# Extra TensorE matmuls after the cross-partition sum of squares in the shared norm routine

A Trainium2 kernel in raw Bass, reviewed for correctness before it was run.

## The reference

~~~python
import jax, jax.numpy as jnp
from jax import lax
import numpy as np
import math
D_MODEL = 1024
BATCH = 1
SEQ = 512
DEPTH = 1
CHUNK = 64
EPS = 1e-6
GMLP_BLOCK = 128
GMLP_GROUPS = 4
GMLP_GROUP_DIM = 128
GMLP_WIDTH = GMLP_GROUPS * GMLP_GROUP_DIM
HG_HEADS = 8
HG_DK = 128
HG_DV = D_MODEL // HG_HEADS
HG_WIDTH = HG_HEADS * HG_DK
HG_VWIDTH = HG_HEADS * HG_DV
N_BRANCH = 2
D_FF = 4 * D_MODEL
IN_SPLITS = (GMLP_WIDTH, GMLP_WIDTH, HG_WIDTH, HG_WIDTH, HG_VWIDTH, HG_VWIDTH, D_MODEL, D_MODEL)
IN_COLS = sum(IN_SPLITS)
def rmsnorm(x, g):
    xf = x.astype(jnp.float32)
    y = xf * lax.rsqrt(jnp.mean(xf * xf, axis=-1, keepdims=True) + EPS)
    return (y * g.astype(jnp.float32)).astype(x.dtype)
def layernorm(x, g, b):
    xf = x.astype(jnp.float32)
    mu = jnp.mean(xf, axis=-1, keepdims=True)
    xc = xf - mu
    y = xc * lax.rsqrt(jnp.mean(xc * xc, axis=-1, keepdims=True) + EPS)
    return (y * g.astype(jnp.float32) + b.astype(jnp.float32)).astype(x.dtype)
def chunk_causal_mask(n):
    c = jnp.arange(n) // CHUNK
    return c[None, :] <= c[:, None]
def gmlp_branch(zu, zv, ln_g, ln_b, w_s, b_s):
    B, S, _ = zu.shape
    nb = S // GMLP_BLOCK
    u = jax.nn.gelu(zu, approximate=False)
    v = layernorm(jax.nn.gelu(zv, approximate=False), ln_g, ln_b)
    v = v.reshape(B, nb, GMLP_BLOCK, GMLP_GROUPS, GMLP_GROUP_DIM)
    w = jnp.where(chunk_causal_mask(GMLP_BLOCK)[None], w_s, 0).astype(v.dtype)
    mixed = jnp.einsum('gqp,bnpgc->bnqgc', w, v) + b_s.T.astype(v.dtype)[None, None, :, :, None]
    return u * mixed.reshape(B, S, GMLP_WIDTH)
def hgrn2_lower_bounds(lb_param):
    p = jax.nn.softmax(lb_param.astype(jnp.float32), axis=0)
    return jnp.cumsum(p, axis=0) - p[0]
def hgrn2_chunkwise(q, k, v, log_f):
    B, S, H, DK = q.shape
    DV = v.shape[-1]
    nc = S // CHUNK
    def to_chunks(t):
        return t.reshape(B, nc, CHUNK, H, t.shape[-1]).transpose(1, 0, 3, 2, 4)
    tri = jnp.tril(jnp.ones((CHUNK, CHUNK), dtype=bool))[:, :, None]
    def step(state, inp):
        qb, kb, vb, gb = inp
        cum = jnp.cumsum(gb, axis=2)
        o_inter = jnp.einsum('bhtk,bhkv->bhtv', qb * jnp.exp(cum), state)
        rel = cum[:, :, :, None, :] - cum[:, :, None, :, :]
        decay = jnp.exp(jnp.where(tri, rel, -jnp.inf))
        scores = jnp.einsum('bhtk,bhsk,bhtsk->bhts', qb, kb, decay)
        o_intra = jnp.einsum('bhts,bhsv->bhtv', scores, vb)
        last = cum[:, :, -1:, :]
        k_dec = kb * jnp.exp(last - cum)
        state = state * jnp.exp(last[:, :, 0, :])[..., None] + jnp.einsum('bhsk,bhsv->bhkv', k_dec, vb)
        return state, o_inter + o_intra
    state0 = jnp.zeros((B, H, DK, DV), jnp.float32)
    _, out = lax.scan(step, state0, (to_chunks(q), to_chunks(k), to_chunks(v), to_chunks(log_f)))
    return out.transpose(1, 0, 3, 2, 4).reshape(B, S, H, DV)
def hgrn2_branch(zq, zf, zi, zo, lb, layer_idx, norm_g):
    B, S, _ = zq.shape
    dt = zq.dtype
    zf32 = zf.astype(jnp.float32)
    if layer_idx == 0:
        log_f = jax.nn.log_sigmoid(zf32)
        k = jax.nn.sigmoid(-zf32)
    else:
        f = lb[None, None, :] + (1.0 - lb[None, None, :]) * jax.nn.sigmoid(zf32)
        log_f = jnp.log(f)
        k = 1.0 - f
    q = jax.nn.silu(zq.astype(jnp.float32))
    heads = lambda t, d: t.reshape(B, S, HG_HEADS, d)
    o = hgrn2_chunkwise(heads(q, HG_DK), heads(k, HG_DK),
                        heads(zi.astype(jnp.float32), HG_DV), heads(log_f, HG_DK))
    o = rmsnorm(o, norm_g) * jax.nn.silu(heads(zo.astype(jnp.float32), HG_DV))
    return o.reshape(B, S, HG_VWIDTH).astype(dt)
def first_inputs(seed: int = 0) -> dict:
    key = jax.random.key(seed)
    ks = jax.random.split(key, 16)
    n = jax.random.normal
    f32 = jnp.float32
    return {
        "x": n(ks[0], (BATCH, SEQ, D_MODEL), f32),
        "w_in": n(ks[1], (DEPTH, D_MODEL, IN_COLS), f32) * D_MODEL ** -0.5,
        "gmlp_ln_g": 1.0 + 0.05 * n(ks[2], (DEPTH, GMLP_WIDTH), f32),
        "gmlp_ln_b": 0.02 * n(ks[3], (DEPTH, GMLP_WIDTH), f32),
        "gmlp_ws": n(ks[4], (DEPTH, GMLP_GROUPS, GMLP_BLOCK, GMLP_BLOCK), f32) * GMLP_BLOCK ** -0.5,
        "gmlp_bs": 1.0 + 0.05 * n(ks[5], (DEPTH, GMLP_GROUPS, GMLP_BLOCK), f32),
        "w_up_a": n(ks[6], (DEPTH, GMLP_WIDTH, D_MODEL), f32) * GMLP_WIDTH ** -0.5,
        "hg_lb": 0.5 * n(ks[7], (DEPTH, HG_WIDTH), f32),
        "hg_norm_g": 1.0 + 0.05 * n(ks[8], (DEPTH, HG_DV), f32),
        "w_up_b": n(ks[9], (DEPTH, HG_VWIDTH, D_MODEL), f32) * HG_VWIDTH ** -0.5,
        "w_out": n(ks[10], (DEPTH, D_MODEL, D_MODEL), f32) * D_MODEL ** -0.5,
        "norm_mix": 1.0 + 0.05 * n(ks[11], (DEPTH, D_MODEL), f32),
        "norm_ffn": 1.0 + 0.05 * n(ks[12], (DEPTH, D_MODEL), f32),
        "w_ff1": n(ks[13], (DEPTH, D_MODEL, D_FF), f32) * D_MODEL ** -0.5,
        "w_ff2": n(ks[14], (DEPTH, D_FF, D_MODEL), f32) * (0.5 * D_FF ** -0.5),
        "final_norm": 1.0 + 0.05 * n(ks[15], (D_MODEL,), f32),
    }
def first_block(x, w_in, gmlp_ln_g, gmlp_ln_b, gmlp_ws, gmlp_bs, w_up_a, hg_lb, hg_norm_g,
              w_up_b, w_out, norm_mix, norm_ffn, w_ff1, w_ff2, final_norm):
    split_points = [int(s) for s in np.cumsum(IN_SPLITS)[:-1]]
    lower_bounds = hgrn2_lower_bounds(hg_lb)
    for l in range(DEPTH):
        h = rmsnorm(x, norm_mix[l])
        proj = h @ w_in[l]
        zu, zv, zq, zf, zi, zo, g_a, g_b = jnp.split(proj, split_points, axis=-1)
        y_a = gmlp_branch(zu, zv, gmlp_ln_g[l], gmlp_ln_b[l], gmlp_ws[l], gmlp_bs[l]) @ w_up_a[l]
        y_b = hgrn2_branch(zq, zf, zi, zo, lower_bounds[l], l, hg_norm_g[l]) @ w_up_b[l]
        mix = jax.nn.sigmoid(g_a) * y_a + jax.nn.sigmoid(g_b) * y_b
        x = x + mix @ w_out[l]
        h = rmsnorm(x, norm_ffn[l])
        x = x + jnp.square(jax.nn.relu(h @ w_ff1[l])) @ w_ff2[l]
    return rmsnorm(x, final_norm)
DEPTH_2 = 2
N_EVEN = (DEPTH_2 + 1) // 2
N_ODD = DEPTH_2 // 2
D_FF_2 = 2816
N_MOD = 9
ATT_HEADS = 4
ATT_QK_DIM = 64
ATT_V_DIM = 2 * ATT_QK_DIM
QK_COLS = ATT_HEADS * 2 * ATT_QK_DIM
ATT_WIDTH = ATT_HEADS * ATT_V_DIM
Q_BLOCK = 128
POOL_WINDOWS = (2, 4, 8, 16)
POOL_GROUPS = len(POOL_WINDOWS)
POOL_WIDTH = D_MODEL // 2
POOL_GROUP_DIM = POOL_WIDTH // POOL_GROUPS
AB_IN_WIDTH = 2 * QK_COLS + ATT_WIDTH + POOL_WIDTH
MIX_WIDTH = ATT_WIDTH + POOL_WIDTH
CONV_WIDTH = D_MODEL
CONV_K = 3
def rmsnorm_2(x, g):
    xf = x.astype(jnp.float32)
    y = xf * lax.rsqrt(jnp.mean(xf * xf, axis=-1, keepdims=True) + EPS)
    return (y * g.astype(jnp.float32)).astype(x.dtype)
def modulated_norm(x, g, shift, scale):
    return rmsnorm_2(x, g) * (1 + scale) + shift
def swiglu(h, wg, wu, wd):
    return (jax.nn.silu(h @ wg) * (h @ wu)) @ wd
def diff_attention(q1, q2, k1, k2, v, lam):
    b, h, s, _ = q1.shape
    nb = s // Q_BLOCK
    scale = ATT_QK_DIM ** -0.5
    kpos = jnp.arange(s)
    def blocks(q):
        return q.reshape(b, h, nb, Q_BLOCK, q.shape[-1]).transpose(2, 0, 1, 3, 4)
    def one_block(args):
        qa, qb, i = args
        qpos = i * Q_BLOCK + jnp.arange(Q_BLOCK)
        mask = kpos[None, :] <= qpos[:, None]
        def probs(q, k):
            sc = jnp.einsum('bhqd,bhkd->bhqk', q, k).astype(jnp.float32) * scale
            sc = jnp.where(mask, sc, -jnp.inf)
            return jax.nn.softmax(sc, axis=-1)
        w = probs(qa, k1) - lam * probs(qb, k2)
        return jnp.einsum('bhqk,bhkd->bhqd', w.astype(v.dtype), v)
    out = lax.map(one_block, (blocks(q1), blocks(q2), jnp.arange(nb)))
    return out.transpose(1, 2, 0, 3, 4).reshape(b, h, s, v.shape[-1])
def multiscale_pool(u, pool_w, pool_scale):
    b, s, _ = u.shape
    uf = u.astype(jnp.float32).reshape(b, s, POOL_GROUPS, POOL_GROUP_DIM)
    cs = jnp.cumsum(uf, axis=1)
    t = jnp.arange(s)
    outs = []
    for g, w in enumerate(POOL_WINDOWS):
        csg = cs[:, :, g]
        lagged = jnp.pad(csg, ((0, 0), (w, 0), (0, 0)))[:, :s]
        cnt = jnp.minimum(t + 1, w).astype(jnp.float32)[None, :, None]
        outs.append((csg - lagged) / cnt - uf[:, :, g])
    d = jnp.stack(outs, axis=2)
    y = jnp.einsum('bsgc,gcd->bsgd', d, pool_w.astype(jnp.float32))
    y = y.reshape(b, s, POOL_WIDTH) * pool_scale.astype(jnp.float32)
    return y.astype(u.dtype)
def attn_pool_mixer(h, layer_idx, w_in, qk_g, lq1, lk1, lq2, lk2, subln_g, pool_w, pool_scale, w_out):
    b, s, _ = h.shape
    proj = h @ w_in
    q, k, v, u = jnp.split(proj, [QK_COLS, 2 * QK_COLS, 2 * QK_COLS + ATT_WIDTH], axis=-1)
    q = rmsnorm_2(q.reshape(b, s, ATT_HEADS, 2, ATT_QK_DIM), qk_g[0]).transpose(0, 2, 3, 1, 4)
    k = rmsnorm_2(k.reshape(b, s, ATT_HEADS, 2, ATT_QK_DIM), qk_g[1]).transpose(0, 2, 3, 1, 4)
    v = v.reshape(b, s, ATT_HEADS, ATT_V_DIM).transpose(0, 2, 1, 3)
    lam_init = 0.8 - 0.6 * math.exp(-0.3 * layer_idx)
    f32 = jnp.float32
    lam = (jnp.exp(jnp.sum(lq1.astype(f32) * lk1.astype(f32)))
           - jnp.exp(jnp.sum(lq2.astype(f32) * lk2.astype(f32))) + lam_init)
    o = diff_attention(q[:, :, 0], q[:, :, 1], k[:, :, 0], k[:, :, 1], v, lam)
    o = rmsnorm_2(o, subln_g) * (1 - lam_init)
    o = o.transpose(0, 2, 1, 3).reshape(b, s, ATT_WIDTH)
    p = multiscale_pool(u, pool_w, pool_scale)
    return jnp.concatenate([o, p], axis=-1) @ w_out
def short_conv_mixer(h, w_in, conv_w, w_out):
    b_gate, c_gate, xin = jnp.split(h @ w_in, 3, axis=-1)
    v = c_gate * xin
    s = v.shape[1]
    vp = jnp.pad(v, ((0, 0), (CONV_K - 1, 0), (0, 0)))
    y = conv_w[0] * vp[:, 0:s]
    for j in range(1, CONV_K):
        y = y + conv_w[j] * vp[:, j:j + s]
    return (b_gate * y) @ w_out
def second_inputs(seed: int = 0) -> dict:
    key = jax.random.key(seed)
    ks = jax.random.split(key, 24)
    f32 = jnp.float32
    def nrm(k, shape, scale):
        return jax.random.normal(k, shape, f32) * scale
    D = D_MODEL
    return {
        "x": nrm(ks[0], (BATCH, SEQ, D), 1.0),
        "c": nrm(ks[1], (BATCH, D), 1.0),
        "norm_g": 1.0 + nrm(ks[2], (DEPTH_2, 3, D), 0.05),
        "w_ada": nrm(ks[3], (DEPTH_2, D, N_MOD * D), D ** -0.5),
        "b_ada": nrm(ks[4], (DEPTH_2, N_MOD * D), 0.02),
        "ffn_wg": nrm(ks[5], (DEPTH_2, 2, D, D_FF_2), D ** -0.5),
        "ffn_wu": nrm(ks[6], (DEPTH_2, 2, D, D_FF_2), D ** -0.5),
        "ffn_wd": nrm(ks[7], (DEPTH_2, 2, D_FF_2, D), D_FF_2 ** -0.5),
        "w_in_ab": nrm(ks[8], (N_EVEN, D, AB_IN_WIDTH), D ** -0.5),
        "qk_norm_g": 1.0 + nrm(ks[9], (N_EVEN, 2, ATT_QK_DIM), 0.05),
        "lambda_q1": nrm(ks[10], (N_EVEN, ATT_QK_DIM), 0.1),
        "lambda_k1": nrm(ks[11], (N_EVEN, ATT_QK_DIM), 0.1),
        "lambda_q2": nrm(ks[12], (N_EVEN, ATT_QK_DIM), 0.1),
        "lambda_k2": nrm(ks[13], (N_EVEN, ATT_QK_DIM), 0.1),
        "subln_g": 1.0 + nrm(ks[14], (N_EVEN, ATT_V_DIM), 0.05),
        "pool_w": nrm(ks[15], (N_EVEN, POOL_GROUPS, POOL_GROUP_DIM, POOL_GROUP_DIM), POOL_GROUP_DIM ** -0.5),
        "pool_scale": 1.0 + nrm(ks[16], (N_EVEN, POOL_WIDTH), 0.1),
        "w_out_ab": nrm(ks[17], (N_EVEN, MIX_WIDTH, D), MIX_WIDTH ** -0.5),
        "w_in_c": nrm(ks[18], (N_ODD, D, 3 * CONV_WIDTH), D ** -0.5),
        "conv_w": nrm(ks[19], (N_ODD, CONV_K, CONV_WIDTH), CONV_K ** -0.5),
        "w_out_c": nrm(ks[20], (N_ODD, CONV_WIDTH, D), CONV_WIDTH ** -0.5),
    }
def second_block(x, c, norm_g, w_ada, b_ada, ffn_wg, ffn_wu, ffn_wd, w_in_ab, qk_norm_g,
              lambda_q1, lambda_k1, lambda_q2, lambda_k2, subln_g, pool_w, pool_scale,
              w_out_ab, w_in_c, conv_w, w_out_c):
    b = x.shape[0]
    c_act = jax.nn.silu(c)
    for l in range(DEPTH_2):
        mod = (c_act @ w_ada[l] + b_ada[l]).reshape(b, N_MOD, 1, D_MODEL)
        sh1, sc1, g1, sh2, sc2, g2, sh3, sc3, g3 = [mod[:, i] for i in range(N_MOD)]
        h = modulated_norm(x, norm_g[l, 0], sh1, sc1)
        x = x + 0.5 * g1 * swiglu(h, ffn_wg[l, 0], ffn_wu[l, 0], ffn_wd[l, 0])
        h = modulated_norm(x, norm_g[l, 1], sh2, sc2)
        if l % 2 == 0:
            e = l // 2
            m = attn_pool_mixer(h, l, w_in_ab[e], qk_norm_g[e], lambda_q1[e], lambda_k1[e],
                                lambda_q2[e], lambda_k2[e], subln_g[e], pool_w[e],
                                pool_scale[e], w_out_ab[e])
        else:
            o = l // 2
            m = short_conv_mixer(h, w_in_c[o], conv_w[o], w_out_c[o])
        x = x + g2 * m
        h = modulated_norm(x, norm_g[l, 2], sh3, sc3)
        x = x + 0.5 * g3 * swiglu(h, ffn_wg[l, 1], ffn_wu[l, 1], ffn_wd[l, 1])
    return x
def setup_inputs(seed=0):
    out = dict(first_inputs(seed))
    for name, value in second_inputs(seed + 1).items():
        if name != "x":
            out[name + "_2"] = value
    return out
def reference(
    x, w_in, gmlp_ln_g, gmlp_ln_b, gmlp_ws, gmlp_bs, w_up_a, hg_lb, hg_norm_g, w_up_b, w_out,
    norm_mix, norm_ffn, w_ff1, w_ff2, final_norm, c_2, norm_g_2, w_ada_2, b_ada_2, ffn_wg_2,
    ffn_wu_2, ffn_wd_2, w_in_ab_2, qk_norm_g_2, lambda_q1_2, lambda_k1_2, lambda_q2_2,
    lambda_k2_2, subln_g_2, pool_w_2, pool_scale_2, w_out_ab_2, w_in_c_2, conv_w_2, w_out_c_2,
):
    x = first_block(
        x, w_in, gmlp_ln_g, gmlp_ln_b, gmlp_ws, gmlp_bs, w_up_a, hg_lb, hg_norm_g, w_up_b,
        w_out, norm_mix, norm_ffn, w_ff1, w_ff2, final_norm,
    )
    return second_block(
        x, c_2, norm_g_2, w_ada_2, b_ada_2, ffn_wg_2, ffn_wu_2, ffn_wd_2, w_in_ab_2,
        qk_norm_g_2, lambda_q1_2, lambda_k1_2, lambda_q2_2, lambda_k2_2, subln_g_2, pool_w_2,
        pool_scale_2, w_out_ab_2, w_in_c_2, conv_w_2, w_out_c_2,
    )
_drawn_inputs = setup_inputs
def setup_inputs(seed=0):
    import zlib
    import numpy as np
    out = dict(_drawn_inputs(seed))
    spreads = {}
    factors = {'gmlp_ln_g': 2.988,
     'gmlp_ln_b': 7.623,
     'hg_norm_g': 2.676,
     'qk_norm_g_2': 8.0,
     'lambda_q1_2': 64.0,
     'lambda_k1_2': 200.0,
     'lambda_q2_2': 4.299,
     'lambda_k2_2': 2.82,
     'subln_g_2': 2.913}
    for name, (base, spread) in spreads.items():
        noise = np.random.default_rng([zlib.crc32(name.encode()), seed]).standard_normal(out[name].shape)
        drawn = base * np.exp(spread * noise) if base else spread * noise
        out[name] = __import__('jax').numpy.asarray(drawn.astype(out[name].dtype))
    for name, factor in factors.items():
        out[name] = (out[name] * factor).astype(out[name].dtype)
    return out
~~~

## The kernel before

This version passed the check below.

Parts that the change does not touch are left out, as marked.

~~~python
from contextlib import ExitStack
import concourse.bass as bass
from concourse import mybir
F32 = mybir.dt.float32
F32R = mybir.dt.float32r
I32 = mybir.dt.int32
U8 = mybir.dt.uint8
ALU = mybir.AluOpType
ACT = mybir.ActivationFunctionType
AX = mybir.AxisListType
ds = bass.ds
P = 128
EPS = 1e-6
class Steps:
    def __init__(self, sem, names, reps=1, base=0):
        self.sem, self.names, self.base, self.per = sem, list(names), base, len(names)
        assert len(set(self.names)) == self.per
        self.end = base + reps * self.per
        self.place = {n: k for k, n in enumerate(self.names)}
        self.cursor = 0
    def one(self, name):
        assert self.names[self.cursor % self.per] == name, (name, self.names[self.cursor % self.per])
# ... lines 23 to 37 left out
):
    _, S, D = x.shape
    DK = D // P
    NT = S // P
    PAN = 2 * P
    UNIT = DK * PAN
    GW = gmlp_ln_g.shape[1]
    FF = w_ff1.shape[2]
    FFG = FF // D
    FF2 = ffn_wg_2.shape[3]
    PAIRS = D // PAN
    HALVES = [64, 32, 16, 8, 4, 2, 1]
    LV = len(HALVES)
    MODS = w_ada_2.shape[2] // P
    AQ = w_ada_2.shape[2] // FFG
    AC = AQ // P
    LAM_INIT = 0.8 - 0.6 * 1.0
    WIN = (2, 4, 8, 16)
    ZU, ZV = 0, GW
    ZQ, ZF, ZI, ZO, GA, GB = (2 * GW + k * D for k in range(6))
    U_HG = 0
    U_GM = U_HG + 4 * PAIRS
    U_MIX = U_GM + 4
    U_OUT = U_MIX + 4 * PAIRS
    U_FF = U_OUT + 4
    u = U_FF + 8 * FFG
    GROUPS = []
# ... lines 65 to 68 left out
    U_FFN = {}
    U_AB = U_ABO = U_C = U_CO = 0
# ... lines 71 to 80 left out
    U_END = u
    assert U_END % 2 == 0
    ctx = ExitStack()
    with ctx:
# ... lines 85 to 93 left out
        def sem(name):
            return ctx.enter_context(nc.semaphore(name))
# ... lines 96 to 102 left out
        stats = sb("stats", [P, 2, S], F32)
        ssq, rstd = stats[:, 0, :], stats[:, 1, :]
        nt = sb("nt", [P, 2, S], F32)
        ev = sb("ev", [P, 2, 2 * S], F32)
        hid = sb("hid", [P, 2 * S], F32)
        ones = sb("ones", [P, P], F32)
        half_ones = sb("half_ones", [P, P], F32)
        ident = sb("ident", [P, P], F32)
# ... lines 111 to 125 left out
        KB = 1024
# ... lines 127 to 181 left out
        po = ctx.enter_context(nc.psum_tensor("po", [P, 2, 2, S], F32))
        pm = ctx.enter_context(nc.psum_tensor("pm", [P, 4, S], F32))
# ... lines 184 to 215 left out
        NORMS = ["mix", "ffn", "final", "00", "01", "02", "10", "11", "12"]
# ... lines 217 to 250 left out
        gm_dve = Steps(s_g_dve, ["wz"] + [f"bn{t}" for t in range(NT)] + [f"ag{t}" for t in range(NT)]
                       + [f"{n}{t}" for t in range(NT) for n in ("n", "g", "b")]
                       + [f"{n}{g}" for g in range(4) for n in ("mb", "mu", "dl")])
        gm_pe = Steps(s_g_pe, ["ws", "mix"])
        mix_act = Steps(s_m_act, ["mh"], reps=PAIRS)
        mix_dve = Steps(s_m_dve, ["m", "ml"], reps=PAIRS, base=1)
# ... lines 257 to 272 left out
        TILES = [(h, i) for h in range(4) for i in range(NT)]
        N_T = len(TILES)
        tile = [f"{h}{i}" for h, i in TILES]
        FILL = [(3, 2), (3, 2), (3, 3), (3, 2), (3, 2), (3, 3), (3, 2), (3, 2), (3, 3),
# ... lines 277 to 322 left out
        C_MIX, C_FFN, C_FINAL, C_NG, C_CONV, C_PS, C_C, C_SUB, C_HG, C_QG = 0, 8, 16, 24, 72, 96, 100, 108, 109, 110
        def norm_cols(name):
            plain = {"mix": C_MIX, "ffn": C_FFN, "final": C_FINAL}
            if name in plain:
                return cols[:, plain[name]:plain[name] + DK], zero8[:, :]
            l, j = int(name[0]), int(name[1])
            return mgain[:, 3 * l + j, :], mod[:, l, 3 * j * DK:(3 * j + 1) * DK]
        AHEAD = [8, 12, 17, 22, 27, 32, 37, 42, 51, 55, 59]
# ... lines 331 to 337 left out
        def wait_x(eng, name, k):
            if name == "mix":
                eng.wait_ge(s_pre_dve, pre_dve.after(f"x{k}"))
            elif name == "00":
# ... lines 342 to 396 left out
                    load(k % 2, at(g, 16, 2 * (U_FF + 4 + k) - 2),
                         wf2[ds(g, 1), :, :, k * PAN:(k + 1) * PAN].rearrange("g p k n -> p (g k) n"))
            def ffn(l, j):
                vg, vu = view(ffn_wg_2[l, j]), view(ffn_wu_2[l, j])
                r0 = 0
                for g, n in enumerate(GROUPS):
                    u0 = U_FFN[l, j, g]
                    with sp.Fori(0, n // 2) as i:
                        load(0, at(i, 4, 2 * u0 - 2), vg[:, :, ds(i * PAN + r0, PAN)])
                        load(1, at(i, 4, 2 * u0), vu[:, :, ds(i * PAN + r0, PAN)])
                    square(ffn_wd_2[l, j, r0:r0 + n * P, :], u0 + n)
                    r0 += n * P
            ffn(0, 0)
            wab = view(w_in_ab_2[0])
            wqk = wab[:, :, 0:8 * P].rearrange("p k (two m) -> p k two m", two=2)
            def load_heads(slot, un, h):
                sp.wait_ge(lo_done, 2 * un - 2)
                dst = w_raw[:, slot, :].rearrange("p (k two n) -> p k two n", k=DK, two=2)
                sp.dma_start(dst[:, :, 0, :], wqk[:, :, 0, h * P:(h + 1) * P]).then_inc(query_landed[slot], 16)
                sp.dma_start(dst[:, :, 1, :], wqk[:, :, 1, h * P:(h + 1) * P]).then_inc(raw_landed[slot], 16)
            load(0, 2 * U_AB - 2, wab[:, :, 6 * PAN:7 * PAN])
            load(1, 2 * (U_AB + 1) - 2, wab[:, :, 7 * PAN:8 * PAN])
            load_heads(0, U_AB + 2, 0)
            load_heads(1, U_AB + 3, 1)
            load(0, 2 * (U_AB + 4) - 2, wab[:, :, 4 * PAN:5 * PAN])
            load_heads(1, U_AB + 5, 2)
            load(0, 2 * (U_AB + 6) - 2, wab[:, :, 5 * PAN:6 * PAN])
            load_heads(1, U_AB + 7, 3)
            square(w_out_ab_2[0], U_ABO)
            ffn(0, 1)
            ffn(1, 0)
            wc = view(w_in_c_2[0])
            with sp.Fori(1, PAIRS // 2 + 1) as i:
                for m in range(6):
                    o = (D, 2 * D, 0)[m % 3] + (m // 3) * PAN
                    load(m % 2, at(i, 12, 2 * (U_C + m - 6) - 2), wc[:, :, ds(i * 2 * PAN + (o - 2 * PAN), PAN)])
            square(w_out_c_2[0], U_CO)
            ffn(1, 1)
            for t in range(NT):
                sp.wait_ge(s_o_dve, out_dve.after(f"c{t}"))
                sp.dma_start(out[0, t * P:(t + 1) * P, :], ev[:, t % 2, :]).then_inc(stored[t % 2], 16)
            for s in range(2):
                sp.wait_ge(stored[s], 8 * NT)
        @block.gpsimd
        def _(pool):
            pool.memset(ones[:, :], 1.0).then_inc(consts_ready, 1)
            pool.memset(half_ones[:, :], 0.0).then_inc(consts_ready, 1)
            pool.memset(ident[:, :], 0.0).then_inc(consts_ready, 1)
            pool.memset(causal[:, :], 0.0).then_inc(consts_ready, 1)
            pool.wait_ge(consts_ready, 4)
            pool.affine_select(out=ident[:, :], in_=ident[:, :], compare_op=ALU.not_equal, fill=1.0, base=0,
                               pattern=[[-1, P]], channel_multiplier=1).then_inc(consts_ready, 1)
            pool.affine_select(out=causal[:, :], in_=causal[:, :], compare_op=ALU.is_ge, fill=-1e30, base=0,
                               pattern=[[-1, P]], channel_multiplier=1).then_inc(consts_ready, 1)
            for h in range(2):
                pool.wait_ge(consts_ready, 6 + h)
                pool.memset(half_ones[64 * h:64 * h + 64, 64 * h:64 * h + 64], 1.0).then_inc(consts_ready, 1)
            pool.wait_ge(consts_ready, 8)
            pool.iota(xor_i[:, :], pattern=[[0, P]], base=0, channel_multiplier=1).then_inc(consts_ready, 1)
            pool.iota(col_i[:, :], pattern=[[1, P]], base=0, channel_multiplier=0).then_inc(consts_ready, 1)
            pool.iota(dif_i[:, :], pattern=[[1, P]], base=0, channel_multiplier=-1).then_inc(consts_ready, 1)
            pool.memset(zero8[:, :], 0.0).then_inc(consts_ready, 1)
            pool.memset(eps_col[:, :], EPS).then_inc(consts_ready, 1)
            pool.memset(one_col[:, :], 1.0).then_inc(consts_ready, 1)
            for o in range(2 * FFG * DK):
                l, g, k = o // (FFG * DK), o // DK % FFG, o % DK
                if o == 0:
                    pool.wait_ge(chunk_done, 2 * U_OUT)
                elif o >= 2:
                    pool.wait_ge(s_ada, o - 1)
                pool.dma_start(ada_in[:, o % 2, :], w_ada_2[l, k * P:(k + 1) * P, g * AQ:(g + 1) * AQ])\
                    .then_inc(ada_landed[o % 2], 16)
            pool.wait_ge(s_a_dve, at_dve.after("inv"))
            taken(pool, U_AB)
            taken(pool, U_AB + 1)
            for g, w in enumerate(WIN):
                src = pu[:, g, :]
                sh = 1
                for m in range(w.bit_length() - 1):
                    dst = hid[:, (m % 2) * S:(m % 2 + 1) * S]
                    if m:
                        pool.wait_ge(s_win, win_pool.after(f"pb{g}{m - 1}"))
                    elif g:
                        pool.wait_ge(s_win, win_pool.after(f"pf{g - 1}"))
                    pool.tensor_tensor(dst[:, sh:S], src[:, sh:S], src[:, 0:S - sh], ALU.add)\
                        .then_inc(s_win, win_pool.one(f"pa{g}{m}"))
                    pool.tensor_copy(dst[:, 0:sh], src[:, 0:sh]).then_inc(s_win, win_pool.one(f"pb{g}{m}"))
                    src, sh = dst, sh * 2
                pool.wait_ge(s_win, win_pool.after(f"pb{g}{w.bit_length() - 2}"))
                pool.tensor_tensor(src[:, 0:w - 1], src[:, 0:w - 1], small[:, 16:16 + w - 1], ALU.mult)\
                    .then_inc(s_win, win_pool.one(f"pd{g}"))
                pool.tensor_scalar(src[:, w - 1:S], src[:, w - 1:S], 1.0 / w, None, ALU.mult)\
                    .then_inc(s_win, win_pool.one(f"pm{g}"))
                pool.wait_ge(s_win, win_pool.after(f"pm{g}"))
                pool.tensor_tensor(pu[:, g, :], src, pu[:, g, :], ALU.subtract)\
                    .then_inc(s_win, win_pool.one(f"pf{g}"))
        @block.tensor
        def _(pe):
            def product(slot, un, kc, hi, lo, wait_k=None, ks=None, between=None, wait_hi=None):
                pe.wait_ge(lo_done, at(un, 2, 1))
                pe.wait_ge(out_taken[slot], at(un, 1, 2 - slot))
                if wait_hi is not None:
                    for k in range(kc):
                        wait_hi(k)
                        if k == DK // 2:
                            pe.wait_ge(lo_done, at(un, 2, 2))
                        for b in range(2):
                            c = slice(k * PAN + b * P, k * PAN + (b + 1) * P)
                            pe.matmul(po[:, slot, b, :], w_hi[:, slot, c], hi[:, k, :], start=(k == 0), stop=False)
                            pe.matmul(po[:, slot, b, :], w_lo[:, slot, c], hi[:, k, :], start=False, stop=False)
                        wait_k(k)
                        for b in range(2):
                            c = slice(k * PAN + b * P, k * PAN + (b + 1) * P)
                            mm = pe.matmul(po[:, slot, b, :], w_hi[:, slot, c], lo[:, k, :],
                                           start=False, stop=(k == kc - 1))
                            if k == kc - 1:
                                mm.then_inc(chunk_done, 1)
                    return
                half_seen = False
                ks = ks or list(range(kc))
                order = [(k, b) for k in ks for b in range(2)]
                if wait_k is None:
                    order = [(k, b) for b in range(2) for k in ks]
                for k, b in order:
                    if between is not None and (k, b) == (ks[0], 1):
                        between()
                    if wait_k is not None and b == 0:
                        wait_k(k)
                    if k >= DK // 2 and not half_seen:
                        half_seen = True
                        pe.wait_ge(lo_done, at(un, 2, 2))
                    wh = w_hi[:, slot, k * PAN + b * P:k * PAN + (b + 1) * P]
                    wl = w_lo[:, slot, k * PAN + b * P:k * PAN + (b + 1) * P]
                    o = po[:, slot, b, :]
                    pe.matmul(o, wh, hi[:, k, :], start=(k == ks[0]), stop=False)
                    pe.matmul(o, wh, lo[:, k, :], start=False, stop=False)
                    mm = pe.matmul(o, wl, hi[:, k, :], start=False, stop=(k == ks[-1]))
                    if k == ks[-1]:
                        mm.then_inc(chunk_done, 1)
            def product_tokens(slot, un, wait_k=None, between=None):
                pe.wait_ge(lo_done, at(un, 2, 1))
                pe.wait_ge(out_taken[slot], at(un, 1, 2 - slot))
                o = po[:, slot, :, :].rearrange("p b (t n) -> p (b t) n", n=PAN)
                for t in range(NT):
                    if between is not None and t == NT // 2:
                        between()
                    for k in range(DK):
                        if wait_k is not None and t == 0:
                            wait_k(k)
                        if t == 0 and k == DK // 2:
                            pe.wait_ge(lo_done, at(un, 2, 2))
                        ah, al = a_hi[:, k, t * P:(t + 1) * P], a_lo[:, k, t * P:(t + 1) * P]
                        wh, wl = w_hi[:, slot, k * PAN:(k + 1) * PAN], w_lo[:, slot, k * PAN:(k + 1) * PAN]
                        pe.matmul(o[:, t, :], ah, wh, start=(k == 0), stop=False)
                        pe.matmul(o[:, t, :], ah, wl, start=False, stop=False)
                        mm = pe.matmul(o[:, t, :], al, wh, start=False, stop=(k == DK - 1))
                    if t % 2 == 1:
                        mm.then_inc(chunk_done, 1)
            def norm_sum(name):
                pe.wait_ge(norm_dve[name].sem, norm_dve[name].after(f"add{DK - 3}"))
                pe.matmul(pm[:, 0, :], ones[:, :], ssq[:, :], start=True, stop=False)
                for k in (DK - 2, DK - 1):
                    pe.wait_ge(s_n_act, norm_act[name].after(f"sq{k}"))
                    mm = pe.matmul(pm[:, 0, :], ones[:, :], sq[:, k % 2, :], start=False, stop=(k == DK - 1))
                mm.then_inc(s_n_pe, norm_pe[name].one("sum"))
            def normed(name):
                return lambda k: pe.wait_ge(norm_dve[name].sem, norm_dve[name].after(f"lo{k}"))
            def normed_hi(name):
                return lambda k: pe.wait_ge(s_n_act, norm_act[name].after(f"hi{k}"))
            pe.wait_ge(consts_ready, 14)
            pe.wait_ge(s_pre_dve, pre_dve.after("zero"))
            pe.wait_ge(vec_landed, 12 * 16)
            pe.transpose(pm[:, 0, 0:112], vec_rows[0:112, :], ident[0:112, 0:112])\
                .then_inc(s_pre_pe, pre_pe.one("vec"))
            for l in range(2):
                pe.transpose(pm[:, 1 + l, 0:MODS], b_rows[:, l, :], ident[0:MODS, 0:MODS])\
                    .then_inc(s_pre_pe, pre_pe.one(f"b{l}"))
            pe.wait_ge(x_landed, 16)
            for k in range(DK):
                if k < 3:
                    pe.wait_ge(s_pre_dve, pre_dve.after(["vec", "b0", "b1"][k]))
                elif k >= 4:
                    pe.wait_ge(s_pre_dve, pre_dve.after(f"x{k - 4}"))
                for t in range(NT):
                    mm = pe.transpose(pm[:, k % 4, t * P:(t + 1) * P], x_in[:, t, k * P:(k + 1) * P], ident[:, :])
                mm.then_inc(s_pre_pe, pre_pe.one(f"x{k}"))
            norm_sum("mix")
            def sixteenth(slot, un, tokens, j):
                if j == 0:
                    pe.wait_ge(lo_done, at(un, 2, 2))
                    pe.wait_ge(out_taken[slot], at(un, 1, 2 - slot))
                if tokens:
                    o = po[:, slot, :, :].rearrange("p b (t n) -> p (b t) n", n=PAN)
                    t = j // 4
                    for k in range(2 * (j % 4), 2 * (j % 4) + 2):
                        ah, al = a_hi[:, k, t * P:(t + 1) * P], a_lo[:, k, t * P:(t + 1) * P]
                        wh, wl = w_hi[:, slot, k * PAN:(k + 1) * PAN], w_lo[:, slot, k * PAN:(k + 1) * PAN]
                        pe.matmul(o[:, t, :], ah, wh, start=(k == 0), stop=False)
                        pe.matmul(o[:, t, :], ah, wl, start=False, stop=False)
                        mm = pe.matmul(o[:, t, :], al, wh, start=False, stop=(k == DK - 1))
                else:
                    b, k = divmod(j, DK)
                    wh = w_hi[:, slot, k * PAN + b * P:k * PAN + (b + 1) * P]
                    wl = w_lo[:, slot, k * PAN + b * P:k * PAN + (b + 1) * P]
                    o = po[:, slot, b, :]
                    pe.matmul(o, wh, a_hi[:, k, :], start=(k == 0), stop=False)
                    pe.matmul(o, wh, a_lo[:, k, :], start=False, stop=False)
                    mm = pe.matmul(o, wl, a_hi[:, k, :], start=False, stop=(k == DK - 1))
                if j % 8 == 7:
                    mm.then_inc(chunk_done, 1)
            product(0, U_HG, DK, a_hi, a_lo, normed("mix"), wait_hi=normed_hi("mix"))
            for m in (1, 2):
                product(m % 2, U_HG + m, DK, a_hi, a_lo)
            product_tokens(1, U_HG + 3)
            def pair(p, tokens):
                u0 = p * 4 + (U_HG + 4)
                def ahead(j0, j1):
                    for j in range(j0, j1):
                        m = j // 16
                        sixteenth(m % 2, u0 + m, m in tokens, j % 16)
                ahead(0, AHEAD[0])
                for n, v in enumerate([LV] + list(range(LV))):
                    if v == LV:
                        pe.wait_ge(s_h_dve, hg_dve.before(p))
                        pe.wait_ge(s_r_act, fr_act.after("qc", p))
                    else:
                        pe.wait_ge(s_h_dve, hg_dve.after(f"K{v}", p))
                        if v >= 2:
                            pe.wait_ge(s_h_dve, hg_dve.after(f"cp{LV if v < 4 else v - 4}", p))
                    out_v = level_scores(v)
                    for t in range(2 * NT):
                        if v == LV:
                            ks, qs = kk[:, t * P:(t + 1) * P], qq[:, t * P:(t + 1) * P]
                        else:
                            ks, qs = kl[:, v % 2, t * P:(t + 1) * P], ql[:, v % 2, t * P // 2:(t + 1) * P // 2]
                        mm = pe.matmul(out_v[:, t, :], ks, qs, start=True, stop=True)
                    mm.then_inc(s_h_pe, hg_pe.one(f"s{v}"))
                    ahead(AHEAD[n], AHEAD[n + 1])
                pe.wait_ge(s_h_dve, hg_dve.after("KD", p))
                for h in range(2):
                    for j in range(NT - 1):
                        n = (NT - 1 - j) * P
                        o = (0, 384, 640)[j]
                        dst = pm[:, 2 * h + (j > 0), (0, 0, 256)[j]:(0, 0, 256)[j] + n]
                        mm = pe.matmul(dst, kd[:, h, j * P:(j + 1) * P], eq[:, h, o:o + n], start=True, stop=True)
                    mm.then_inc(s_h_pe, hg_pe.one(f"x{h}"))
                ahead(AHEAD[LV + 1], AHEAD[LV + 2])
                pe.wait_ge(s_h_act, hg_act.after("sc1", p))
                pe.wait_ge(out_taken[1], p * 4 + (U_HG + 6))
                for h in range(2):
                    for i in range(NT):
                        dst = pm[:, h, i * P:(i + 1) * P]
                        mm = pe.matmul(dst, zi[:, i, h * P:(h + 1) * P], st[:, h * NT + i, :],
                                       start=True, stop=(i == 0))
                        for j in range(i):
                            o = (0, 384, 640)[j] + (i - 1 - j) * P
                            mm = pe.matmul(dst, zi[:, j, h * P:(h + 1) * P], sc[:, h, o:o + P],
                                           start=False, stop=(j == i - 1))
                mm.then_inc(s_h_pe, hg_pe.one("o"))
                ahead(AHEAD[LV + 2], AHEAD[LV + 3])
                pe.wait_ge(s_h_act, hg_act.after("sqo", p))
                for h in range(2):
                    mm = pe.matmul(pm[:, 2 + h, :], ones[:, :], kl[:, 1, h * S:(h + 1) * S], start=True, stop=True)
                mm.then_inc(s_h_pe, hg_pe.one("ss"))
                ahead(AHEAD[LV + 3], 64)
            with pe.Fori(0, PAIRS - 1) as p:
                pair(p, (3,))
            pair(PAIRS - 1, (2, 3))
            pe.wait_ge(gm_landed, 4 * 16)
            pe.wait_ge(s_h_dve, hg_dve.end)
            for g in range(4):
                mm = pe.transpose(pm[:, 0, g * P:(g + 1) * P], gm_in[:, 0, g * P:(g + 1) * P], ident[:, :])
            mm.then_inc(s_g_pe, gm_pe.one("ws"))
            product(0, U_MIX, DK, a_hi, a_lo)
            for n in range(NT):
                pe.wait_ge(s_g_dve, gm_dve.after(f"b{n}"))
                for g in range(4):
                    mm = pe.matmul(pm[:, g, n * P:(n + 1) * P], gv[:, n, g * P:(g + 1) * P], ws_t[:, g, :],
                                   start=True, stop=True)
            mm.then_inc(s_g_pe, gm_pe.one("mix"))
            def branches(i, first=False):
                u0 = i * 4 + U_MIX
                if not first:
                    product(0, u0, DK, a_hi, a_lo)
                product(1, u0 + 1, GW // P, d_hi, d_lo,
                        lambda k: pe.wait_ge(s_g_dve, gm_dve.after(f"dl{k}")))
                product(0, u0 + 2, DK, a_hi, a_lo)
                product(1, u0 + 3, DK, c_hi, c_lo)
            branches(0, first=True)
            with pe.Fori(1, PAIRS) as i:
                branches(i)
            def down(u0, kc, wait_k, ks=None):
                with pe.Fori(0, 2) as i:
                    for v in range(2):
                        product(v, i * 2 + u0 + v, kc, b_hi, b_lo, wait_k if v == 0 else None, ks)
            down(U_OUT, DK, lambda k: pe.wait_ge(s_m_dve, mix_dve.after("ml", k // 2)))
            norm_sum("ffn")
            def modulation(q):
                pe.wait_ge(s_asum, asum.after("rd", q))
                pe.wait_ge(masks_ready, LV + 4 + 17)
                for r in range(4):
                    mm = pe.matmul(pm[:, 3, 0:AC], quarter_cols[:, r, :],
                                   ada_red[:, :].rearrange("p (j r) -> p j r", r=4)[:, :, r],
                                   start=(r == 0), stop=(r == 3))
                mm.then_inc(s_mod_pe, mod_pe.one("mod"))
            def hidden_group(g, first=False):
                u0 = g * 8 + U_FF
                for v in range(4):
                    product(v % 2, u0 + v, DK, a_hi, a_lo, normed("ffn") if first and v == 0 else None,
                            wait_hi=normed_hi("ffn") if first and v == 0 else None)
                for v in range(4):
                    product(v % 2, u0 + 4 + v, DK, b_hi, b_lo,
                            (lambda k: pe.wait_ge(s_f_dve, ff_dve.after(f"lo{k // 2}", g))) if v == 0 else None)
                    if v == 2:
                        modulation(g)
            hidden_group(0, first=True)
            with pe.Fori(1, FFG) as g:
                hidden_group(g)
            norm_sum("final")
            def ffn(l, j):
                name = f"{l}{2 * j}"
                norm_sum(name)
                for g, n in enumerate(GROUPS):
                    u0 = U_FFN[l, j, g]
                    with pe.Fori(0, n // 2) as i:
                        product(0, i * 2 + u0, DK, a_hi, a_lo, normed(name) if g == 0 else None,
                                wait_hi=normed_hi(name) if g == 0 else None)
                        product(1, i * 2 + u0 + 1, DK, a_hi, a_lo)
                    if name == "00" and g == 2:
                        modulation(FFG + 2)
                    down(u0 + n, n, lambda k: pe.wait_ge(s_w_dve, ffn_dve[l, j, g].after("lo", k // 2)))
# ... lines 728 to 731 left out
            def head_sum(v):
                pe.wait_ge(s_a_act, at_act.after(f"sq{v}"))
                for b in range(2):
                    mm = pe.matmul(pm[:, 2 + b, :], half_ones[:, :], ev[:, v % 2, b * S:(b + 1) * S],
                                   start=True, stop=True)
                mm.then_inc(s_a_pe, at_pe.one(f"n{v}"))
            def scores(n):
                h, i = TILES[n]
                for r in range(2):
                    pe.matmul(pm[:, r, 0:(i + 1) * P], qk[64 * r:64 * r + 64, h, i * P:(i + 1) * P],
                              qk[64 * r:64 * r + 64, 4 + h, 0:(i + 1) * P], start=True, stop=False)
                for r in range(2):
                    mm = pe.matmul(pm[:, r, i * P:(i + 1) * P], ident_r[:, :], causal_r[:, :], start=False, stop=True)
                mm.then_inc(s_a_pe, at_pe.one(f"s{h}{i}"))
            def pooled(g):
                pe.wait_ge(s_win, win_pool.after(f"pf{g}"))
                pe.matmul(pm[:, 2 + g % 2, :], pool_m[:, g, :], pu[:, g, :], start=True, stop=True)\
                    .then_inc(s_a_pe, at_pe.one(f"pool{g}"))
            def outputs(n):
# ... lines 751 to 760 left out
            def output_sum(h):
                pe.wait_ge(s_a_act, at_act.after(f"sqo{h}"))
                if h == 0:
                    pe.wait_ge(s_a_dve, at_dve.after("py3"))
                pe.matmul(pm[:, 2, :], ones[:, :], ssq[:, :], start=True, stop=True)\
                    .then_inc(s_a_pe, at_pe.one(f"ss{h}"))
            def heads_step(un, j):
# ... lines 768 to 794 left out
            OUT_ORDER = [4, 5, 6, 7, 0, 1, 2, 3]
# ... lines 796 to 895 left out
        def _(act):
# ... lines 897 to 908 left out
            def norm(name, u0=None):
                na, nd = norm_act[name], norm_dve[name]
                log_exp_table()
                for k in range(DK):
# ... lines 913 to 917 left out
                    act.activation(sq[:, k % 2, :], xT[:, k, :], ACT.Square).then_inc(s_n_act, na.one(f"sq{k}"))
                if name == "mix":
                    weight_hi(0, s=0)
                act.wait_ge(s_n_pe, norm_pe[name].after("sum"))
# ... lines 922 to 929 left out
                for k in range(DK):
# ... lines 931 to 933 left out
                    if k in (2, 4):
                        if name == "mix":
                            weight_hi(1, (k // 2 - 1,), s=1)
                        elif u0 is not None:
# ... lines 938 to 940 left out
            act.activation(c_act[:, :], cols[:, C_C:C_C + DK], ACT.Exp, scale=-1.0)\
                .then_inc(s_pre_act, pre_act.one("ec"))
            norm("mix")
            def flat(buf):
                return buf.rearrange("p b n -> p (b n)")
# ... lines 946 to 1095 left out
            with act.Fori(0, PAIRS - 1) as p:
                pair(p, True)
            pair(PAIRS - 1, False)
            act.activation(flat(gu[:, 2:4, :]), flat(sq[:, :, :]), ACT.Gelu).then_inc(s_g_act, gm_act.one("gu1"))
# ... lines 1100 to 1140 left out
            with act.Fori(0, FFG - 1) as g:
                hidden_group(g)
            hidden_group(FFG - 1, last=True)
            norm("final", U_FF + 8 * FFG - 4)
            def ffn(l, j, before):
# ... lines 1146 to 1205 left out
            def exps(n):
                h, i = TILES[n]
                N = (i + 1) * P
# ... lines 1209 to 1214 left out
            def output_squares(h):
                act.wait_ge(s_a_pe, at_pe.after(f"o{h}{NT - 1}"))
                act.activation(ssq[:, :], po[:, 1, 1, :], ACT.Square).then_inc(s_a_act, at_act.one(f"sqo{h}"))
            def output_logs(h):
                act.wait_ge(s_a_pe, at_pe.after(f"ss{h}"))
# ... lines 1220 to 1232 left out
            for k in range(N_T):
                h, i = TILES[k]
                N = (i + 1) * P
# ... lines 1236 to 1291 left out
        def _(dve):
# ... lines 1293 to 1300 left out
            def add_squares(name, chunks):
                na, nd = norm_act[name], norm_dve[name]
                for k in chunks:
                    dve.wait_ge(s_n_act, na.after(f"sq{k}"))
                    if k == 0:
                        ins = dve.tensor_copy(ssq[:, :], sq[:, 0, :])
                    else:
                        dve.wait_ge(nd.sem, nd.after(f"add{k - 1}"))
                        ins = dve.tensor_tensor(ssq[:, :], ssq[:, :], sq[:, k % 2, :], ALU.add)
                    ins.then_inc(nd.sem, nd.one(f"add{k}"))
            def norm(name, u0=None):
# ... lines 1312 to 1338 left out
                lo(DK - 1)
                if name == "mix":
                    weight_lo(1, s=1)
                elif u0 is not None:
                    weight_lo(u0 + 5, (1,), s=1)
            def residual(u0, gates=None, then=None, more=True, beside=None):
                for v in range(4):
                    if then is not None and v:
# ... lines 1347 to 1379 left out
            for k in range(DK):
                dve.wait_ge(s_pre_pe, pre_pe.after(f"x{k}"))
                dve.tensor_copy(xT[:, k, :], pm[:, k % 4, :]).then_inc(s_pre_dve, pre_dve.one(f"x{k}"))
                if 1 <= k <= DK - 2:
                    add_squares("mix", (k - 1,))
            def halves(buf, h):
                return buf.rearrange("p (b n) -> p b n", n=2 * h)
            weight_lo(0, s=0)
            norm("mix")
            dve.wait_ge(consts_ready, 14)
            dve.tensor_tensor(xor_i[:, :], xor_i[:, :], col_i[:, :], ALU.bitwise_xor).then_inc(masks_ready, 1)
# ... lines 1391 to 1419 left out
            def sums(p):
                for j in range(2 * NT):
                    dve.tensor_tensor_scan(cum[:, j * P:(j + 1) * P], ones[:, :], ev[:, 1, j * P:(j + 1) * P], 0.0,
                                           ALU.mult, ALU.add).then_inc(s_r_dve, fr_dve.one(f"cum{j}"))
                cv3 = cum[:, :].rearrange("p (h n) -> p h n", h=2)
# ... lines 1425 to 1531 left out
            with dve.Fori(0, PAIRS - 1) as p:
                pair(p, True)
            pair(PAIRS - 1, False)
            dve.wait_ge(s_g_act, gm_act.after("ws"))
# ... lines 1536 to 1545 left out
            for t in range(NT):
# ... lines 1547 to 1552 left out
                dve.tensor_tensor(gv[:, t, :], gv[:, t, :], ev[:, 1, 512:1024], ALU.add)\
                    .then_inc(s_g_dve, gm_dve.one(f"b{t}"))
            dve.wait_ge(s_g_pe, gm_pe.after("mix"))
            for g in range(4):
                bs = gm_in[:, 1, g * P:(g + 1) * P].unsqueeze(1).to_broadcast([P, NT, P])
# ... lines 1558 to 1629 left out
            def hidden_group(g, first=False, last=False):
                for k in range(DK):
# ... lines 1632 to 1655 left out
                    else:
# ... lines 1657 to 1667 left out
                        if k == DK - 1:
                            add_bias(0, g)
            hidden_group(0, first=True)
            with dve.Fori(1, FFG - 1) as g:
                hidden_group(g)
            hidden_group(FFG - 1, last=True)
            add_squares("final", (4, 5))
            block_mods(0)
# ... lines 1676 to 1688 left out
            def ffn(l, j, before):
                norm(f"{l}{2 * j}", before)
                for g, n in enumerate(GROUPS):
# ... lines 1692 to 1711 left out
                    if (l, j) == (0, 0):
                        for i in range(n // 2):
                            pair(i, True)
                    else:
                        with dve.Fori(0, n // 2) as i:
# ... lines 1717 to 1770 left out
            def maxima(n):
                h, i = TILES[n]
                N = (i + 1) * P
                sc2 = pm[:, 0:2, 0:N]
                nb = small[:, 8 + 2 * (n % 2):10 + 2 * (n % 2)]
                dve.wait_ge(s_a_pe, at_pe.after(f"s{h}{i}"))
                dve.tensor_reduce(nb, sc2, AX.X, ALU.max, negate=True).then_inc(s_a_dve, at_dve.one(f"mx{h}{i}"))
            def weights(n):
                h, i = TILES[n]
                N = (i + 1) * P
# ... lines 1781 to 1896 left out
_INS = ["x", "w_in", "gmlp_ln_g", "gmlp_ln_b", "gmlp_ws", "gmlp_bs", "w_up_a", "hg_lb", "hg_norm_g", "w_up_b",
# ... lines 1898 to 1901 left out
_OUTS = [((1, 512, 1024), "float32")]
def kernel(**inputs):
# ... lines 1904 to 1909 left out
    for name in _INS:
        a = _np.ascontiguousarray(inputs[name])
        arrays[f"in_{name}_dram"] = a
        args.append(nc.dram_tensor(f"in_{name}_dram", a.shape, _mybir.dt.from_np(a.dtype), kind="ExternalInput").ap())
    for i, (shape, dtype) in enumerate(_OUTS):
        dt = _mybir.dt.from_np(_np.dtype(dtype))
        args.append(nc.dram_tensor(f"out_{i}_dram", shape, dt, kind="ExternalOutput").ap())
# ... lines 1917 to 1921 left out
~~~

## The change

Each RMS norm leaves TensorE idle while ScalarE and VectorE turn the summed squares into a scale and rebuild the normalized activations. The change issues three more full-width matmuls of `ones` by `ssq` into the otherwise free bank `pm[:, 1, :]`, directly after the matmul that signals `sum`. They keep the PE array active so that its clock is less likely to drop before the next product. Their result is never read, and the first norm, `mix`, is left as it was.

~~~diff
--- before.py
+++ after.py
@@ -558,8 +558,11 @@
                 for k in (DK - 2, DK - 1):
                     pe.wait_ge(s_n_act, norm_act[name].after(f"sq{k}"))
                     mm = pe.matmul(pm[:, 0, :], ones[:, :], sq[:, k % 2, :], start=False, stop=(k == DK - 1))
                 mm.then_inc(s_n_pe, norm_pe[name].one("sum"))
+                if name != "mix":
+                    for _ in range(3):
+                        pe.matmul(pm[:, 1, :], ones[:, :], ssq[:, :], start=True, stop=True)
             def normed(name):
                 return lambda k: pe.wait_ge(norm_dve[name].sem, norm_dve[name].after(f"lo{k}"))
             def normed_hi(name):
                 return lambda k: pe.wait_ge(s_n_act, norm_act[name].after(f"hi{k}"))
~~~

## The check

The check is the build for the chip, then a run in the instruction-level simulator with its race detector on. The run must end, and the outputs must be finite and agree with the reference within bounds. The ways it can end:

A. it passes
B. a data race: two accesses to the same memory (SBUF, PSUM or DRAM) that nothing orders, a PSUM bank conflict among them
C. a semaphore race: a wait that different increments can meet, or an increment or clear that is not ordered with a wait and can change what the wait sees
D. deadlock or hang: instructions wait on each other for ever, whether the build finds the cycle, the simulator stops, or the run times out
E. NaN or inf turns up in an output or on the way
F. wrong values: finite, but they differ from the reference by more than the check allows
G. a read of memory that was never written or still holds another tile's data, or an access out of bounds
H. the build refuses the kernel: no space, an operand or instruction that the hardware rules do not allow, or a check of the builder such as low-precision accumulation
I. the chip stops the program with an error

## The review, before the run

**What is added.** `norm_sum` runs for nine names, and eight of them gain three matmuls. Each reads `ones` and `ssq` and writes `pm[:, 1, :]`. None carries a `then_inc`, and all come after `mm.then_inc(s_n_pe, norm_pe[name].one("sum"))`. A wait on `sum` therefore does not cover them. They are covered only by a later PE increment, since matmuls complete in program order (the Trainium skill, "TensorE: Matmul & The Clock Gate").

**Semaphore counts.** No increment or wait is added, so the `Steps` cursors and totals are unchanged. The extra matmuls wait on nothing new, so there is no new deadlock.

**Operands.** `ones` and `ssq` are F32 `[P, P]` and `[P, S]`, as in the existing sum. The output is 512 fp32, one bank. `ssq` was written through `add5`, which `norm_sum` has waited for. Shape, dtype and initialization are safe.

**`pm[:, 1, :]`, earlier readers.**
- Before `ffn`, DVE reads the gMLP mix from all four banks. PE has passed `gm_dve.after(f"dl{k}")` for k = 0..3 in `branches`, and each `dl` should follow the read of its group.
- Before `02`, the score readers feed the attention outputs that PE has already consumed.
- `modulation` uses bank 3 and the norm sum uses bank 0.
- `start=True` clears the written bits of bank 1 only, so bank 0's sum is intact while ACT reads it.

No conflict is visible in bank 1.

**`ssq`, next writer.** This is the doubtful buffer. The next norm begins with `dve.tensor_copy(ssq[:, :], sq[:, 0, :])`, which waits only for `s_n_act` at `sq0`. For most names a product lies between the two norms. DVE's residual waits for that product's `chunk_done`, which comes from PE matmuls later than the extra ones, so the old reads are finished:
- `ffn` to `final`: the hidden-group products lie between. Safe.
- `00` to `01`, `02` to `10`, `10` to `11`: FFN products lie between. Safe.
- `01` to `02`: the attention products lie between. ACT's `output_squares` also writes `ssq`, after `at_pe.after(f"o{h}{NT - 1}")`, a later PE step. Safe.
- `11` to `12`: the conv products lie between. Safe.

**`final` to `00` is different.** The first block ends with a norm and the second starts with one on its result. On PE, `norm_sum("final")` is followed by `ffn(0, 0)`, whose first act is `norm_sum(name)` with `00`. No product stands between them.

The chain to the next write of `ssq` is:
1. PE signals `sum` of `final`.
2. ACT computes `rstd`.
3. The final norm writes `xT`.
4. ACT squares chunk 0 for `00`.
5. DVE copies it into `ssq` as `add0`.

This chain starts at the `sum` increment, before the three extra reads. The first PE increment after those reads is `sum` of `00`, which itself waits for `add5` of `00`, after `add0` has overwritten `ssq`. Nothing makes `add0` wait for the extra matmuls.

Before the change the same chain was complete, because the last reader of `ssq` came before the `sum` increment. Now there is a write-after-read between PE and DVE that only timing separates.

Each extra matmul streams 512 columns, at least 213 ns warm and 427 ns cold. The chain on the other side is a few ACT and DVE passes over 512 columns. The reads may well finish first, but that is not an order. The product's values do not matter either, since `pm[:, 1, :]` is discarded, so wrong output is unlikely. A race detector that follows semaphores reports the pair.

**Hidden lines.** `wait_x` for `00` and the tail of `norm` are not shown. They cannot supply the order, because PE has no shown increment between the extra matmuls and `sum` of `00`. If ACT used `ssq` as scratch after `sum`, the race would appear even earlier, at `ffn`.

**Least trusted place.** The read of `ssq` by the extra matmuls of `final`, against `add0` of `00`. A completion increment on the last extra matmul, waited for before `add0`, would close it. Moving `sum` onto that matmul would also order it, at the cost of delaying the norm.

A 0.14, B 0.80, C 0.01, D 0.01, E 0.01, F 0.01, G 0.01, H 0.01, I 0.00

Forecast: B.

## The result

The version failed with a data race.

~~~text
RaceCondition: Single-core race (core 0)
WRITE(stats_56) without proper synchronization with prior op READ(stats_56) which is PE instruction #4102, but this WRITE is only synchronized with PE instructions through #4099.
Prior Instruction I-3991 :  PE Matmult out=[dt.float32@pm_set+512:[[2048, 128], [1, 512]]] in=[dt.float32@stats_56_set:[[1024, 128], [1, 512]], dt.float32@ones_60_set:[[128, 128], [1, 128]]] start_tensor_calc=True stop_tensor_calc=True tile_size=(128, 128) tile_position=(0, 0) 
Current Instruction I-12082 : DVE TensorCopy wait:S[norm_act]>=47 out=[dt.float32@stats_56_set:[[1024, 128], [1, 512]]] in=[dt.float32@sq_55_set:[[1024, 128], [1, 512]]]  update:S[norm_dve]++1
~~~

## The repair

A later version passed the same check. Against the failing version:

~~~diff
--- before.py
+++ after.py
@@ -555,19 +555,19 @@
             def norm_sum(name):
                 pe.wait_ge(norm_dve[name].sem, norm_dve[name].after(f"add{DK - 3}"))
                 pe.matmul(pm[:, 0, :], ones[:, :], ssq[:, :], start=True, stop=False)
                 for k in (DK - 2, DK - 1):
                     pe.wait_ge(s_n_act, norm_act[name].after(f"sq{k}"))
                     mm = pe.matmul(pm[:, 0, :], ones[:, :], sq[:, k % 2, :], start=False, stop=(k == DK - 1))
                 mm.then_inc(s_n_pe, norm_pe[name].one("sum"))
                 if name != "mix":
                     for _ in range(3):
-                        pe.matmul(pm[:, 1, :], ones[:, :], ssq[:, :], start=True, stop=True)
+                        pe.matmul(pm[:, 1, :].rearrange("p (t n) -> p t n", n=P), ones[:, :], ones[:, :].unsqueeze(1).to_broadcast([P, NT, P]), start=True, stop=True)
             def normed(name):
                 return lambda k: pe.wait_ge(norm_dve[name].sem, norm_dve[name].after(f"lo{k}"))
             def normed_hi(name):
                 return lambda k: pe.wait_ge(s_n_act, norm_act[name].after(f"hi{k}"))
             pe.wait_ge(consts_ready, 14)
             pe.wait_ge(s_pre_dve, pre_dve.after("zero"))
             pe.wait_ge(vec_landed, 12 * 16)
             pe.transpose(pm[:, 0, 0:112], vec_rows[0:112, :], ident[0:112, 0:112])\
                 .then_inc(s_pre_pe, pre_pe.one("vec"))
~~~

## Why

**The fault.** The failing version adds, after the matmul that signals `sum`:

`pe.matmul(pm[:, 1, :], ones[:, :], ssq[:, :], start=True, stop=True)`

It runs three times and carries no `then_inc`. Engines that wait for `sum` learn that the real sum is done. They learn nothing about these three later reads of `ssq`.

**Matching the message.**
- The prior instruction is a PE matmul that writes `pm_set+512` and reads `stats` and `ones`, with both start and stop set. `pm` has 512 columns per bank, so `+512` is `pm[:, 1, :]`. Of the lines shown, only the added one has this output and these inputs: the real sum writes bank 0, and `output_sum` writes bank 2.
- The current instruction is a DVE copy from chunk 0 of `sq` into the start of `stats`, which is `ssq`. That is `ins = dve.tensor_copy(ssq[:, :], sq[:, 0, :])`, step `add0` of a norm.
- The write is ordered with PE through #4099, and the read is #4102. A gap of three fits #4099 as the signalling matmul and three unsignalled ones after it.

**Which norm.** The copy waits for `S[norm_act]>=47`, so 46 increments precede that norm's `sq0`. The step lists are left out. `sq0` to `sq7`, `hi0` to `hi7` and two further steps would make 18 for `mix` and 18 for `ffn`. A `final` without `hi` steps would make 10. The total is 18 + 18 + 10 = 46, so 47 would be `sq0` of `00`. This is an inference, but the code points to the same place. With loops run out, the matmuls and transposes of the PE code shown number 4102 through the third extra matmul of `final`. After `norm_sum("final")` the PE code shown goes on to `ffn`, whose first act is `norm_sum(name)`; the calls of `ffn` themselves are left out.

**Order of events.**
1. PE raises `sum` for `final` and goes on to the three extra reads of `ssq`.
2. ACT, waiting on `norm_pe[name].after("sum")`, continues. The final norm is applied and ACT squares chunk 0 for `00`.
3. DVE sees `sq0` and overwrites `ssq`.
4. The next shown PE increment is `sum` of `00`, which comes only after `add{DK - 3}` of `00`, later than the overwrite.

Nothing makes step 3 wait for the reads in step 1. Before the change the last read of `ssq` on PE in a norm came before the matmul that carries the increment, so the same chain was enough.

**The repair.** The decisive part is the moving operand: `ssq[:, :]` becomes `ones[:, :].unsqueeze(1).to_broadcast([P, NT, P])`. The extra matmuls now read only `ones`. The only write to `ones` that is shown is the Pool `memset` at the start, and PE waits for `consts_ready` at 14 before any of this.

With no read of `ssq` by the extra matmuls, the PE side of this race is gone. This removes the conflict and does not merely hide it. The reads go for all eight norms at once.

The `rearrange("p (t n) -> p t n", n=P)` on the output only gives it the same `[P, NT, P]` shape. It still covers 4 × 128 = 512 columns of bank 1. The extra matmuls still carry no increment, and the repaired version passed with their writes to bank 1 in place.

**Not settled.** The definition of `norm_act` is left out, so the pair `final`/`00` rests on arithmetic and code order. Only one race is printed, so the failing run does not show whether later norms would also have raced. No figure shows whether the extra matmuls help speed. Putting an increment on the last extra matmul and having `add0` wait for it should also order the pair (not run).

## On a chip

Wrong output is unlikely on a chip even if the copy overtook the reads: the extra matmuls would sum a mixture of old and new `ssq`, and no line shown reads that product from `pm[:, 1, :]`, while the `ssq` that DVE writes is unaffected. This rests on the code shown, with some readers of `pm` left out; no chip run is shown.

## The review in hindsight

The forecast was right in letter and place. The deciding step was to note that all three matmuls come after `mm.then_inc(s_n_pe, ...)` and then to ask, for each pair of consecutive norms, what later PE increment stands before the next write of `ssq`. That singled out "`final` to `00`", where no product intervenes, and named the write as `add0`. The message shows just that copy from chunk 0 of `sq`, and its count of 47 fits `00`.

The closing of bank 1 also held: the repair keeps the bank 1 writes unsignalled and passes. The estimate that the reads "may well finish first" was rightly not taken as an order. The "Safe" entries for later norms are not tested by the failing run, which prints a single race.

## What to carry to other kernels

A matmul added only to keep an engine busy is still a reader of its operands, and its discarded result does not exempt it from ordering. When instructions are placed after the one that carries the increment, list each buffer they read or write and find the next conflicting access; check that its wait reaches an increment that fires once they have completed, such as one carried by the last of them, and not one on a trailing nop. In a routine called many times, check each pair of consecutive calls, above all the pair with no other work between. A filler matmul that reads operands whose earlier writes its engine has already waited for and that have no later writer, as the repair does with `ones`, leaves those reads nothing to race with; its output still has to be checked.
